# A change to a kernel

A Trainium2 kernel in Tile. Each change is traced through the code before it is run; then its result is given, and at the end why.

## The inputs

From the reference program:

~~~python
D_MODEL = 2048
BATCH = 1
SEQ = 256
DEPTH = 2
SSM_WIDTH = D_MODEL // 2
SSM_GROUP = 16
SSM_GROUPS = SSM_WIDTH // SSM_GROUP
SSM_STATE = 64
ATTN_WIDTH = D_MODEL - SSM_WIDTH
HEAD_DIM = 64
ATTN_HEADS = ATTN_WIDTH // (2 * HEAD_DIM)
MIX_WIDTH = SSM_WIDTH + ATTN_WIDTH
IN_WIDTH = 2 * SSM_WIDTH + 4 * ATTN_WIDTH
ROPE_THETA = 10000.0
Q_BLOCK = 128
NORM_EPS = 1e-6
DT_MIN = 1e-3
DT_MAX = 1e-1
DEPTH_2 = 1
CHUNK = 64
PLE_DIM = 256
RW_HEADS = 16
RW_HEAD_DIM = 64
RW_WIDTH = RW_HEADS * RW_HEAD_DIM
RW_DECAY_LORA = 64
RW_A_LORA = 64
RW_GATE_LORA = 160
RW_GN_EPS = 64e-5
RW_COLS = 3 * RW_WIDTH + RW_DECAY_LORA + RW_A_LORA + RW_GATE_LORA
RW_SPLITS = (RW_WIDTH, 2 * RW_WIDTH, 3 * RW_WIDTH, 3 * RW_WIDTH + RW_DECAY_LORA, 3 * RW_WIDTH + RW_DECAY_LORA + RW_A_LORA)
MLA_HEADS = 8
MLA_Q_RANK = 512
MLA_KV_RANK = 512
MLA_NOPE = 128
MLA_ROPE = 64
MLA_V = 128
MLA_COLS = MLA_Q_RANK + MLA_KV_RANK + MLA_ROPE
ROPE_BASE = 10000.0
GATE_COLS = 2 * D_MODEL
D_FF = 5632
def setup_inputs(seed=0):
    out = dict(first_inputs(seed))
    for name, value in second_inputs(seed + 1).items():
        if name != "x":
            out[name + "_2"] = value
    return out
def setup_inputs(seed=0):
    import zlib
    import numpy as np
    out = dict(_drawn_inputs(seed))
    spreads = {}
    factors = {'norm_g': 6.398,
     'ssm_a_re': 64.0,
     'ssm_a_im': 58.544,
     'ssm_b_re': 64.0,
     'ssm_b_im': 64.0,
     'ssm_c_re': 64.0,
     'ssm_c_im': 64.0,
     'ssm_log_step': 64.0,
     'b_glu': 8.0,
     'lam_q1': 3.916,
     'lam_k1': 8.0,
     'lam_q2': 8.0,
     'sub_g': 8.0,
     'rw_w2_2': 28.853,
     'rw_lnx_w_2': 32.752,
     'rw_lnx_b_2': 34.368,
     'mla_q_norm_2': 8.0,
     'mla_kv_norm_2': 8.0,
     'post_mix_norm_2': 3.713,
     'pre_ffn_norm_2': 3.775,
     'conv_b_2': 3.839,
     'post_ffn_norm_2': 18.195,
     'ple_norm_2': 23.62,
     'rw_k_k_2': 3.755,
     'rw_k_a_2': 2.902,
     'rw_r_k_2': 2.995}
    for name, (base, spread) in spreads.items():
        noise = np.random.default_rng([zlib.crc32(name.encode()), seed]).standard_normal(out[name].shape)
        drawn = base * np.exp(spread * noise) if base else spread * noise
        out[name] = __import__('jax').numpy.asarray(drawn.astype(out[name].dtype))
    for name, factor in factors.items():
        out[name] = (out[name] * factor).astype(out[name].dtype)
    return out
~~~

## The kernel

This version passes the check below. Parts that the changes do not touch are left out, as marked.

~~~python
import math
from contextlib import ExitStack, nullcontext
import concourse.bass as bass
import concourse.tile as tile
from concourse import mybir
from concourse.masks import make_identity
F32 = mybir.dt.float32
F32R = mybir.dt.float32r
I32 = mybir.dt.int32
AF = mybir.ActivationFunctionType
ALU = mybir.AluOpType
AX = mybir.AxisListType
# ... lines 13 to 16 left out
NEG = -1e30
KB = 2
class Net:
# ... lines 20 to 26 stand in the diff
        self.wraw = pool("wraw", b["raw"])
# ... lines 28 to 34 stand in the diff
        self.side = iter(())
        self.lanes = [[], [], []]
        self.due = self.side_due = 0.0
# ... lines 38 to 40 left out
        pool, tag, bufs = self.slots
# ... lines 42 to 48 left out
    def hold(self, ins, back=2):
        if self.hist:
            self.tc.add_manual_dep(ins.ins, self.hist[max(0, len(self.hist) - 1 - back)], mybir.DependencyInfo(
                mybir.DependencyClass.Sync, mybir.DependencyReason.DATA), reason="hold")
# ... lines 53 to 60 stand in the diff
        return self.small["th"].tile([128, 128], F32, tag="th", name=name)
    def ty(self, name, n):
        return self.small["ty"].tile([128, 16], F32, tag="ty", name=name)[:, :n]
    def ty2(self, name):
        return self.small["ty"].tile([128, 2, 2, 32], F32, tag="ty2", name=name, bufs=3)
    def thn(self, name, n):
        return self.th(name)[:, :n]
    def bank(self, name):
        return self.aux.tile([128, 512], F32, tag="aux", name=name)
# ... lines 70 to 78 left out
    def split(self, hi, lo, src):
        self.nc.scalar.copy(hi, src)
        self.nc.vector.tensor_sub(lo, src, hi)
    def vectors(self, pool, name, specs):
        nc = self.nc
        t = self.th("vecs")
# ... lines 85 to 88 left out
        ps = self.bank("vecs_ps")
# ... lines 90 to 107 left out
        while any(c is chain for lane in self.lanes for c in lane):
            self.step()
    def start(self, chain, lane=0):
        self.lanes[lane].append(chain)
        return chain
    def rsqrt(self, dst, src, scale, eps, n):
        nc = self.nc
        v = (self.ty if n <= 16 else self.thn)("rs_v", n)
        t = (self.ty if n <= 16 else self.thn)("rs_t", n)
        nc.vector.tensor_scalar(v, src, scale, eps, op0=ALU.mult, op1=ALU.add)
        nc.vector.tensor_scalar(t.bitcast(I32), v.bitcast(I32), 1, None, op0=ALU.logical_shift_right)
        nc.vector.tensor_scalar(dst.bitcast(I32), t.bitcast(I32), -1.0, float(0x5F3759DF), op0=ALU.mult, op1=ALU.add)
        for _ in range(3):
            nc.vector.tensor_mul(t, dst, dst)
            nc.vector.scalar_tensor_tensor(t, t, -0.5, v, op0=ALU.mult, op1=ALU.mult)
            nc.vector.scalar_tensor_tensor(dst, t, 1.5, dst, op0=ALU.add, op1=ALU.mult)
    def sincos(self, sin, cos, cm1, ang, n, eng):
        nc = self.nc
        k = self.th("sc_k")[:, :n]
        t = self.th("sc_t")[:, :n]
        M = 12582912.0
        eng.tensor_scalar(k, ang, 1.0 / (2 * math.pi), M, op0=ALU.mult, op1=ALU.add)
# ... lines 130 to 143 left out
        eng.tensor_scalar(cos, k, 1.0, None, op0=ALU.add)
    def gemm(self, xh, xl, w, blocks, feat, evac, outer=False, pair=False, before=None, rate=1.0):
# ... lines 146 to 152 left out
        for bi, k0 in order:
            nw, src = blocks[bi]
            if bi not in pts:
                pts[bi] = [self.acc.tile([128, 512], F32, tag="acc", name="acc") for _ in range(2 if not feat or nw > 256 else 1)]
# ... lines 157 to 165 left out
    def product(self, xh, xl, kt, k0, nk, nw, src, feat, pts, fresh=False):
        nc = self.nc
        raw = self.wraw.tile([128, KB, 512], F32, tag="wraw", name="wraw")
        hi = self.whi.tile([128, KB, 512], F32R, tag="whi", name="whi")
        lo = self.wlo.tile([128, KB, 512], F32R, tag="wlo", name="wlo")
        src(self, raw, k0, nk)
# ... lines 172 to 175 left out
        nc.scalar.copy(hi[:, :nk, :nw], raw[:, :nk, :nw])
        nc.vector.tensor_sub(lo[:, :nk, :nw], raw[:, :nk, :nw], hi[:, :nk, :nw])
        if feat:
            fs = [slice(f * 128, min(nw, f * 128 + 128)) for f in range((nw + 127) // 128)]
            def mul(i, f, w, x, stop=False):
                o = pts[f // 2][:fs[f].stop - fs[f].start, (f % 2) * 256:(f % 2) * 256 + 256]
                first = k0 + i == 0 and f % 2 == 0 and w is hi and x is xh
                return nc.tensor.matmul(o, w[:, i, fs[f]], x[k0 + i], start=first, stop=stop, skip_group_check=True)
            if fresh:
                for i in range(nk):
                    for w in (hi, lo):
                        for f in range(len(fs)):
                            mul(i, f, w, xh)
                for i in range(nk):
                    for f in range(len(fs)):
                        mm = mul(i, f, hi, xl, k0 + i == kt - 1)
            else:
                for i in range(nk):
                    for f in range(len(fs)):
                        mul(i, f, hi, xh)
                        mul(i, f, hi, xl)
                        mm = mul(i, f, lo, xh, k0 + i == kt - 1)
        else:
            for i in range(nk):
                k = k0 + i
                st, sp = k == 0, k == kt - 1
                for t in range(2):
                    o = pts[t][:, :nw]
                    tsl = slice(t * 128, t * 128 + 128)
                    nc.tensor.matmul(o, xh[k][:, tsl], hi[:, i, :nw], start=st, stop=False)
                    nc.tensor.matmul(o, xh[k][:, tsl], lo[:, i, :nw], start=False, stop=False)
                    mm = nc.tensor.matmul(o, xl[k][:, tsl], hi[:, i, :nw], start=False, stop=sp)
        self.hist.append(mm.ins.name)
    @staticmethod
    def cols(w, c0, nw=512):
        def src(self, raw, k0, nk):
# ... lines 212 to 218 left out
    def setup(self):
        nc, cp, I = self.nc, self.cp, self.I
# ... lines 221 to 225 left out
        with self.tc.high_priority():
            self.v1 = self.vectors(cp, "v1", [("c", fr(I["c"]), 16), ("b_ada", fr(I["b_ada"]), 96)])
            c = self.v1["c"]
            th = self.th("cth")[:, :16]
# ... lines 230 to 232 left out
    def rotations(self):
        nc, cp, I = self.nc, self.cp, self.I
# ... lines 235 to 246 left out
        fl = lambda t: t[:].rearrange("p a b -> p (a b)")
        self.sincos(fl(self.sin), fl(self.cos), None, ang.rearrange("p a b -> p (a b)"), 128, nc.vector)
    def setup_first(self):
        nc, I = self.nc, self.I
        V = lambda nm: [self.cf.tile([128, 16], F32, name=f"{nm}{l}") for l in range(2)]
        self.scl, self.shf, self.gate = V("scl"), V("shf"), V("gate")
# ... lines 253 to 278 left out
        nc, I, cp = self.nc, self.I, self.cp
# ... lines 280 to 284 left out
        nc, I, cp = self.nc, self.I, self.cp
# ... lines 286 to 291 left out
        ps = self.bank("dskip_ps")
# ... lines 293 to 295 left out
    def mod_block(self, l, c0, gap, dst, rows_ps=None):
        nc = self.nc
        tag = "mod_acc2" if rows_ps is not None and c0 // 512 % 2 else "mod_acc"
        acc = self.cf.tile([128, 1024], F32, tag=tag, name="mod_acc")
# ... lines 300 to 302 left out
        for k in range(16):
            raw = self.wraw.tile([128, KB, 512], F32, tag="wraw", name="wada")
# ... lines 305 to 339 left out
        ps = self.bank("mod_ps")
# ... lines 341 to 351 left out
        pts = [[self.acc.tile([128, 512], F32, tag="acc", name="acc") for _ in range(2)] for _ in blocks]
# ... lines 353 to 402 left out
            self.nc.gpsimd.tensor_add(s["acc"], s["acc"], sq)
# ... lines 404 to 413 left out
        ps = self.bank("sum_ps")
# ... lines 415 to 424 left out
        ps = self.bank("spread")
# ... lines 426 to 442 left out
        return self.nc.vector.scalar_tensor_tensor(lo, x, g, hi, op0=ALU.mult, op1=ALU.subtract)
    def rstd(self, x, name, n=D, eps=EPS):
        nc = self.nc
        ss = self.ty("ss", 2)
        for t in range(2):
            junk = self.big("junk") if n > 512 else self.t2("junk")
# ... lines 449 to 452 left out
    def feat_pair(self, name, kt=16):
        hs, ls = [], []
        for p in range(0, kt, 8):
            h, lo = self.big(name + "h", F32R), self.big(name + "l", F32R)
# ... lines 457 to 464 left out
    def s5_scalars(self):
        nc, cp, I, eng = self.nc, self.cp, self.I, self.nc.gpsimd
# ... lines 467 to 484 left out
        ps = self.bank("s5_t")
# ... lines 486 to 489 left out
        re, im, x, th = (par[:, i, :] for i in range(4))
        T = lambda nm: sc(64)
# ... lines 492 to 513 left out
        t1, t2 = T("s5t1"), T("s5t2")
# ... lines 515 to 544 left out
    def s5_maps(self, l, out):
        nc, I = self.nc, self.I
# ... lines 547 to 575 left out
        for blk in range(8):
            P0 = blk * 4
            b = bt[:, :, P0:P0 + 4, :]
            vt = self.tmp("s5v", "ta")[:].rearrange("p (a i P r q) -> p a i P r q", a=2, i=2, P=4, r=4)
# ... lines 580 to 618 left out
    def s5_chain(self, l, uT, maps, hs, ls):
        nc = self.nc
        wts, kc, cT = maps
        X = self.X[:]
# ... lines 623 to 628 left out
        for q in range(4):
            P0 = q * 8
            for i in range(2):
                ps = self.bank("s5g")
                for p in range(8):
                    P = P0 + p
# ... lines 635 to 650 left out
        def powers(blk):
            P0 = blk * 4
            vt = self.tmp("s5vw", "ta")[:].rearrange("p (a i P w q) -> p a i P w q", a=2, i=2, P=4, w=4)
# ... lines 654 to 669 left out
        for grp in range(2):
            yt = self.big("s5y")
            yg = yt[:, :1024].rearrange("p (b j c) -> p b j c", b=4, j=4)
            yf = yt[:, 1024:].rearrange("p (b r c) -> p b r c", b=4, r=4)
            for bb in range(4):
# ... lines 675 to 679 left out
                T = self.toep[blk % 2]
# ... lines 681 to 701 left out
    def rope(self, dst, src, which, t, n):
# ... lines 703 to 706 left out
        a = self.t1("ropea")[:].rearrange("p (n d) -> p n d", d=32)[:, :n]
        b = self.t1("ropeb")[:].rearrange("p (n d) -> p n d", d=32)[:, :n]
# ... lines 709 to 725 left out
    def diff_attention(self, qT, kT, v, nlam, sg, zd, hs, ls):
# ... lines 727 to 729 left out
        def scores(u):
# ... lines 731 to 733 left out
            mx = self.ty("da_mx", 4)
            p = self.t2("da_p")
# ... lines 736 to 739 left out
            for m in range(2):
                nc.vector.tensor_tensor_reduce(p[m], sps[m][:, :n], self.tri[:, 256 - n:], 1.0, -3e38,
                                               ALU.add, ALU.max, mx[:, m:m + 1])
# ... lines 743 to 745 left out
            rr = self.ty("da_r", 2)
            nc.vector.reciprocal(rr, mx[:, 2:4])
            nc.gpsimd.tensor_scalar(p[1], p[1], rr[:, 1:2], nlam[:, 0:1], op0=ALU.mult, op1=ALU.mult)
            nc.vector.scalar_tensor_tensor(p[0], p[0], rr[:, 0:1], p[1], op0=ALU.mult, op1=ALU.add)
            units[u] = p[0]
        def weights(u):
# ... lines 752 to 756 left out
            wT = self.t1("da_wT")
            nc.scalar.copy(wT[:, :n], tps[:, :n])
            units[u] = wT, tps
        def values(u):
            h, t = u // 2, u % 2
            wT, tps = units.pop(u)
            if u % 4 == 0:
                pairs[h // 2] = self.t2("da_y"), self.ty("da_ss", 4)
            yk, ss = pairs[h // 2]
# ... lines 766 to 770 left out
            junk = self.th("da_j")
            nc.scalar.activation(junk[:], yk[:, a * 128:a * 128 + 128], AF.Square, accum_out=ss[:, a:a + 1])
        def gated(p):
            yk, ss = pairs.pop(p)
            r = self.ty("da_rs", 4)
            self.rsqrt(r, ss, 1.0 / 128, EPS, 4)
            y = yk[:].rearrange("p (a e) -> p a e", a=4)
            nc.gpsimd.tensor_mul(y, y, r.unsqueeze(2).to_broadcast([128, 4, 128]))
            za = self.t2("za")
# ... lines 780 to 803 left out
    def layer(self, l, xr, R, kept, maps):
        nc, I = self.nc, self.I
# ... lines 806 to 812 left out
        lv = self.t1("lv")[:].rearrange("p (a b) -> p a b", a=4)
# ... lines 814 to 816 left out
        for i in range(2):
            nc.vector.tensor_tensor_reduce(lv[:, 2 * i, :], lv[:, 2 * i, :], lv[:, 2 * i + 1, :], 1.0, 0.0,
                                           ALU.mult, ALU.add, ld[:, i:i + 1])
# ... lines 820 to 824 left out
        scl, shf, gate = self.scl[l], self.shf[l], self.gate[l]
# ... lines 826 to 844 left out
        gh, gl = self.feat_pair("g", 8)
        chain = self.start(self.s5_chain(l, uT, maps, gh, gl))
        zd = self.dram.tile([2, 4, 128, 512], F32, name=f"z{l}")
# ... lines 848 to 854 stand in the diff
            return ev
        self.gemm(xh, xl, w, self.blocks(w, 1024, 2048), True, ev_z(0))
        self.gemm(xh, xl, w, self.blocks(w, 5120, 6144), True, ev_z(1))
# ... lines 858 to 860 left out
        v = [v_t[:, :1024], v_t[:, 1024:]]
        def ev_qk(dst):
# ... lines 863 to 869 stand in the diff
            return ev
        def ev_v(bi, pts):
# ... lines 872 to 880 left out
        yh, yl = self.feat_pair("ys", 8)
# ... lines 882 to 890 left out
        def ev_gb(bi, pts):
            for f in range(4):
# ... lines 893 to 895 left out
                nc.vector.scalar_tensor_tensor(chunked(k), byrow(k), 1.0, chunked(k), op0=ALU.add, op1=ALU.mult)
# ... lines 897 to 908 left out
        sq = self.misc[:, 1024:] if l == 0 else self.big("sq")[:]
        wo = I["w_out"][l]
        def rows(c0):
            def src(self, raw, k0, nk):
                r0 = k0 * 128
                nc.sync.dma_start(raw[:, :nk, :], wo[r0:r0 + nk * 128, c0:c0 + 512].rearrange("(k p) f -> p k f", p=128))
            return 512, src
        new = [self.big(f"xn{t}") for t in range(2)]
        ss = [self.sums() for _ in range(l + 1)]
        keep = self.dram.tile([8, 128, 512], F32, name="xk") if l == 0 else None
# ... lines 919 to 925 stand in the diff
                    k, cs = 2 * p + a, slice(a * 256, a * 256 + 256)
                    nc.vector.scalar_tensor_tensor(out[:, cs], pts[i][:, cs], gate[:, k:k + 1], old[:, cs], op0=ALU.mult, op1=ALU.add)
                for n, s in enumerate(ss):
                    q = sq[:, n * 512:n * 512 + 512] if p == 0 else self.t2("sq")[:]
                    if n == 0:
                        nc.scalar.activation(q, out, AF.Square)
                    else:
                        for a in range(2):
                            cs = slice(a * 256, a * 256 + 256)
                            nc.scalar.activation(q[:, cs], out[:, cs], AF.Square, scale=self.v1["final_g"][:, 2 * p + a:2 * p + a + 1])
# ... lines 936 to 944 left out
        return new, ss, keep, maps
    def first(self):
        nc, I = self.nc, self.I
# ... lines 948 to 950 left out
        self.X = self.cf.tile([128, 2, 32, 64], F32, name="X")
# ... lines 952 to 966 left out
        for l in range(2):
            with self.tc.high_priority():
                R = self.spread(r)
                if l == 0:
                    Rs = self.misc[:, 1536:1792]
                    nc.vector.tensor_copy(Rs, R)
                    R = Rs
            xr, ss, kept, maps = self.layer(l, xr, R, kept, maps)
            if l == 0:
                with self.tc.high_priority():
                    r = self.sum_end(ss[0], 1.0 / D, EPS, "r1")
        return xr, ss
    def scaled(self, dst, ps, R):
        n, m = ps.shape[0], ps.shape[1] // 256
        v = lambda a: a.rearrange("p (a t) -> p a t", a=m)
# ... lines 982 to 988 stand in the diff
            nc.scalar.mul(di, zi, self.omu[:, F + i:F + i + 1])
            nc.vector.scalar_tensor_tensor(di[:, 1:], zi[:, :255], self.mu[:, F + i:F + i + 1], di[:, 1:],
                                           op0=ALU.mult, op1=ALU.add)
    def rw_setup(self):
        nc, I, cs = self.nc, self.I, self.cs
# ... lines 994 to 1001 left out
        nc.vector.tensor_scalar(ka[:], self.rv["rw_k_a_2"], -1.0, 1.0, op0=ALU.mult, op1=ALU.add)
# ... lines 1003 to 1006 left out
        t = self.th("mu_last")
        nc.sync.dma_start(t[:1, 64:96], I["rw_mu_2"][0:1, 3328:])
        nc.vector.memset(t[:1, :64], 0.0)
        ps = self.bank("mu_ps")
# ... lines 1011 to 1013 left out
        nc.vector.tensor_scalar(self.omu[:], mu[:], -1.0, 1.0, op0=ALU.mult, op1=ALU.add)
# ... lines 1015 to 1026 left out
    def rw_lora(self, xh, xl, w, before, norming):
# ... lines 1028 to 1032 left out
        def src(self, raw, k0, nk):
            rows = w[k0 * 128:(k0 + nk) * 128, :].rearrange("(k p) f -> p k f", p=128)
            for o, c, n in ((0, 3072, 256), (256, 4384, 64), (320, 3328, 32)):
                nc.sync.dma_start(raw[:, :nk, o:o + n], rows[:, :, c:c + n])
        def ev(bi, pts):
            self.finish(norming)
            self.shift_mix(wg, pts[0][:], 24)
            z, part = self.t1("ml_kf"), slice(64, 96)
            self.scaled(z[:96, :], pts[1][:96, 0:256], self.R2)
            nc.scalar.mul(g1[part, :], z[part, :], self.omu[part, 26:27])
            nc.vector.scalar_tensor_tensor(g1[part, 1:], z[part, :255], self.mu[part, 26:27], g1[part, 1:], op0=ALU.mult, op1=ALU.add)
            nc.scalar.activation(wa[:64], wa[:64], AF.Tanh)
            for g in (g0, g1[part, :]):
                nc.scalar.activation(g, g, AF.Tanh, scale=0.5)
                nc.vector.tensor_scalar(g, g, 0.5, 0.5, op0=ALU.mult, op1=ALU.add)
            self.start(keys(z))
        def keys(kf):
# ... lines 1050 to 1052 left out
            x = self.t1("ml_kr")[:].rearrange("p (t n) -> p t n", t=2)
# ... lines 1054 to 1063 left out
    def rw_parts(self, at, vt):
        big = lambda name, n: self.cs.tile([128, n], F32, tag=name, name=name, bufs=2)[:]
        h = lambda i: at[:, i * 512:i * 512 + 512]
        return dict(
            Q=big("rw_Q", 2048).rearrange("p (h c m) -> p h c m", h=4, c=4),
            BT=big("rw_BT", 1024).rearrange("p (F c m) -> p F c m", F=2, c=4),
            SV=big("rw_SV", 1024).rearrange("p (c h v) -> p c h v", c=4, h=4),
# ... lines 1071 to 1077 stand in the diff
        rv, rc, wl = self.rv, self.rc, self.wl
        Q, BT, SV, PC, RB, U64 = (m[n] for n in ("Q", "BT", "SV", "PC", "RB", "U64"))
        part = lambda i: at[:, i * 512:i * 512 + 512].rearrange("p (F t) -> p F t", F=2)
        r, k, kkr, vb = (part(i) for i in range(4))
        fl = lambda a: a.rearrange("p F t -> p (F t)")
        bones, reset = rc[:, 0:128], rc[:, 128:384]
        pair_mask = [rc[:, 384 + 128 * o:512 + 128 * o] for o in range(2)]
# ... lines 1085 to 1095 stand in the diff
            nc.tensor.matmul(ps[:, i * 256:i * 256 + 256], bones, sq[:, i * 256:i * 256 + 256], start=True, stop=True)
        nc.vector.tensor_scalar(fl(vb), ps[:], 1e-24, None, op0=ALU.max)
        nc.scalar.activation(fl(vb), fl(vb), AF.Sqrt)
        nc.vector.reciprocal(fl(vb), fl(vb))
        nc.vector.tensor_mul(fl(kkr), fl(kkr), fl(vb))
        pw, pa = self.bank("rw_pw"), self.bank("rw_pa")
        for i in range(2):
            F = 2 * u + i
            Fs = slice(F * 128, F * 128 + 128)
# ... lines 1105 to 1107 left out
        BK = m["bk"].rearrange("p (F c m) -> p F c m", F=2, c=4)
        for i in range(2):
            F = 2 * u + i
            L, a = self.t1("rw_L"), self.t1("rw_a")
            nc.scalar.activation(L[:], pw[:, i * 256:i * 256 + 256], AF.Tanh, bias=rv["rw_w0_2"][:, F:F + 1], scale=0.5)
            nc.scalar.activation(a[:], pa[:, i * 256:i * 256 + 256], AF.Tanh, bias=rv["rw_a0_2"][:, F:F + 1], scale=0.5)
            nc.vector.tensor_scalar(L[:], L[:], 1.0, None, op0=ALU.add)
            nc.vector.tensor_tensor_scan(L[:], reset, L[:], 0.0, ALU.mult, ALU.add)
            eL = self.t2("rw_eL")[:, :260].rearrange("p (c t) -> p c t", c=4)
# ... lines 1117 to 1119 left out
            en = self.t1("rw_en")
            nc.scalar.activation(en[:], L[:], AF.Exp, scale=C0)
            km = self.t1("rw_m")
            nc.vector.tensor_scalar(km[:], a[:], rv["rw_k_a_2"][:, F:F + 1], rv["ka1"][:, F:F + 1], op0=ALU.mult, op1=ALU.add)
            pool.tensor_mul(k[:, i, :], k[:, i, :], km[:])
            nc.vector.tensor_scalar(a[:], a[:], 0.5, 0.5, op0=ALU.mult, op1=ALU.add)
            nc.vector.tensor_mul(a[:], a[:], kkr[:, i, :])
            yield
            c4 = lambda t: t.rearrange("p (c t) -> p c t", c=4)
            for o in range(2):
                q4 = Q[rows[o], 2 * i + o]
                ca, cr = rows[o], rows[1 - o]
                nc.vector.scalar_tensor_tensor(q4[:, :, ca], c4(kkr[rows[o], i, :]), -1.0, eL[rows[o], :, 0:64], op0=ALU.mult, op1=ALU.mult)
# ... lines 1133 to 1135 left out
            nc.vector.scalar_tensor_tensor(r[:, i, :], r[:, i, :], rv["rw_r_k_2"][:, F:F + 1], k[:, i, :], op0=ALU.mult, op1=ALU.mult)
            yield
        ps = self.bank("rw_vt")
# ... lines 1139 to 1150 left out
        nc.vector.tensor_mul(fl(vb), pb[:], fl(v))
# ... lines 1152 to 1161 left out
        fc = lambda a: a.rearrange("p (F c m) -> p F c m", F=2, c=4)
        bc = lambda a, n: a.unsqueeze(1).to_broadcast([a.shape[0], 4, n])
# ... lines 1164 to 1211 left out
        ps = self.bank("rw_in")
# ... lines 1213 to 1225 left out
        yield
    def rw_chunks(self, u, lora, m, oh, ol):
# ... lines 1228 to 1235 stand in the diff
            t, cc = c // 2, c % 2
            pq = self.bank("rw_pq")
# ... lines 1238 to 1241 left out
            rp = self.th("rw_rp")
# ... lines 1243 to 1253 left out
            if c < 3:
# ... lines 1255 to 1258 left out
                new = self.th("rw_st")
# ... lines 1260 to 1270 left out
                nc.tensor.matmul(pq[rows[1 - o], qo(o, i)], RB[rows[o], i, c, :], SV[rows[o], c, h, :],
                                 start=False, stop=True, skip_group_check=True)
# ... lines 1273 to 1301 stand in the diff
            for t in range(2):
                nc.tensor.transpose(ps[:, i * 256 + t * 128:i * 256 + t * 128 + 128],
                                    yt[:, t * 256 + i * 128:t * 256 + i * 128 + 128], self.ident[:])
# ... lines 1305 to 1312 stand in the diff
    def mla_input(self, xh, xl, w, i):
        nc = self.nc
        g = self.rv[("mla_q_norm_2", "mla_kv_norm_2")[i]]
        hl = self.big("mla_c", F32R)
        hs = [hl[:, i * 256:i * 256 + 256] for i in range(4)]
        ls = [hl[:, 1024 + i * 256:1024 + i * 256 + 256] for i in range(4)]
        def ev(bi, pts):
# ... lines 1320 to 1326 stand in the diff
            self.rsqrt(rs, ss, 1.0 / 512, EPS, 2)
            nc.vector.tensor_mul(rs, rs, self.r2)
            for t in range(2):
                x = self.t2("ml_x")
# ... lines 1331 to 1333 left out
        def turn(xn):
            yield
            yield
            for k0 in range(0, 4, 2):
# ... lines 1338 to 1342 left out
                for k in (k0, k0 + 1):
                    f = self.t1("ml_f")
# ... lines 1345 to 1350 left out
    def mla_heads(self, ops):
        nc, I = self.nc, self.I
        def heads(w3, h0, nh, o, m):
            def src(self, raw, k0, nk):
                for i in range(nk):
                    nc.sync.dma_start(raw[:, i, :].rearrange("p (h m) -> p h m", h=nh),
# ... lines 1357 to 1366 left out
                    self.copy(dst[:, o:o + 512], pts[i][:])
            return ev
# ... lines 1369 to 1375 stand in the diff
        def ev_v(bi, pts):
            for t in range(2):
# ... lines 1378 to 1387 left out
    def mla_attention(self, qn, kn, vm, qp, hs, ls):
# ... lines 1389 to 1391 left out
        def scores(u):
# ... lines 1393 to 1399 left out
            p, mx = self.t1("ml_p")[:, :n], self.ty("ml_mx", 4)
            nc.vector.tensor_tensor_reduce(p, sp[:, :n], self.chm[:, 256 - n:], 1.0, -3e38, ALU.add, ALU.max, mx[:, 0:1])
# ... lines 1402 to 1406 left out
        def weights(u):
# ... lines 1408 to 1412 left out
            wT = self.t1("ml_wT")
# ... lines 1414 to 1430 left out
    def product_sums(self, xh, xl, w, gain, tail=8):
        nc = self.nc
        y = [self.big(f"py{t}") for t in range(2)]
        acc = self.big("py_sq")
        s = self.sums()
# ... lines 1436 to 1442 stand in the diff
                for a in range(2):
                    cs = slice(a * 256, a * 256 + 256)
# ... lines 1445 to 1448 left out
        I = self.I
# ... lines 1450 to 1454 left out
    def ffn(self, uh, ul, before, R):
        nc, I, cw = self.nc, self.I, self.cw
        w = I["w_up_2"][0]
        fh, fl = self.feat_pair("ff", 40)
        t = self.big("ffx", F32R)
        fh += [t[:, i * 256:i * 256 + 256] for i in range(4)]
        fl += [t[:, 1024 + i * 256:1280 + i * 256] for i in range(4)]
        gt = {}
        def conv(dst, ps, f):
            nc.scalar.activation(dst, ps, AF.Identity, bias=cw[:, 3, f:f + 1], scale=cw[:, 2, f:f + 1])
            nc.vector.scalar_tensor_tensor(dst[:, 1:], ps[:, :255], cw[:, 1, f:f + 1], dst[:, 1:], op0=ALU.mult, op1=ALU.add)
            nc.vector.scalar_tensor_tensor(dst[:, 2:], ps[:, :254], cw[:, 0, f:f + 1], dst[:, 2:], op0=ALU.mult, op1=ALU.add)
        def ev(bi, pts):
            self.finish(self.norming)
            j, val = bi // 2, bi % 2
            for i in range(2):
                g = self.t2("ffg") if not val else None
                z = self.fs.tile([128, 512], F32, tag="fz", name="fz", bufs=2)[:]
                self.scaled(z, pts[i][:], R)
                for a in range(2):
# ... lines 1475 to 1480 left out
                    else:
                        y = self.t1("ffv")
                        conv(y[:], ps, 44 + f)
                        nc.gpsimd.tensor_mul(y[:], y[:], gt.pop(f))
                        self.split(fh[f], fl[f], y[:])
# ... lines 1486 to 1488 left out
        self.gemm(uh, ul, w, bl, True, ev, before=before)
        return fh, fl
# ... lines 1491 to 1500 left out
        ps = self.bank("pT")
# ... lines 1502 to 1506 left out
    def embed(self):
        nc, I = self.nc, self.I
        hs, ls = self.emb
        ed = self.dram.tile([256, D], F32, name="ed")
        def ev(bi, pts):
            for t in range(2):
                e = self.t2("e")
# ... lines 1514 to 1518 left out
    def mixers(self, xr, ss):
        nc, I, w = self.nc, self.I, self.I["w_in_2"][0]
        gain = self.ty("gain2", 16)
# ... lines 1522 to 1529 left out
        def norms():
            for _ in range(2):
                yield
            ps = [self.sum_matmul(s) for s in ss]
            yield
            w = self.ty("rw", 4)
            nc.vector.tensor_scalar(w[:, 0:2], ps[0], 1.0 / D, EPS, op0=ALU.mult, op1=ALU.add)
            nc.vector.tensor_scalar(w[:, 2:4], ps[1], 1.0 / D, None, op0=ALU.mult)
            nc.vector.scalar_tensor_tensor(w[:, 2:4], w[:, 0:2], EPS, w[:, 2:4], op0=ALU.mult, op1=ALU.add)
# ... lines 1539 to 1553 left out
        self.rw_setup()
        gd = self.dram.tile([16, 128, 512], F32, name="gd")
# ... lines 1556 to 1562 stand in the diff
            self.gemm(xh, xl, w, [self.cols(w, 4448 + 512 * b) for b in bl], True, ev, rate=1.0)
        at, vt = {}, {}
        def rk(u):
            def src(self, raw, k0, nk):
                for a in range(2):
                    c = a * 1024 + u * 256
                    nc.sync.dma_start(raw[:, :nk, a * 256:a * 256 + 256],
# ... lines 1570 to 1575 left out
        def vv(u):
            t = self.big("rw_v")
            vt[u] = vt[u + 1] = t
# ... lines 1579 to 1584 left out
        lora = self.rw_lora(xh, xl, w, before, norming)
        mem = {}
        def unit(u):
            mem[u] = self.rw_parts(at[u], vt[u])
            yield from self.rw_keys(u, at[u], vt[u][:, u % 2 * 512:u % 2 * 512 + 512].rearrange("p (F t) -> p F t", F=2), lora, mem[u])
            last.append(self.start(self.rw_chunks(u, lora, mem[u], rh, rl), 1))
# ... lines 1591 to 1614 left out
        mix = [self.big(f"mix{t}") for t in range(2)]
        oh, ol = self.feat_pair("mix")
        def ev_b(which):
# ... lines 1618 to 1624 stand in the diff
                        nc.vector.scalar_tensor_tensor(m, g[:], 1.0, pts[i][:], op0=ALU.add, op1=ALU.mult)
                    else:
                        nc.vector.scalar_tensor_tensor(g[:], g[:], 1.0, pts[i][:], op0=ALU.add, op1=ALU.mult)
                        nc.gpsimd.tensor_add(m, m, g[:])
                        for a in range(2):
                            k, cs = 2 * p + a, slice(a * 256, a * 256 + 256)
                            nc.scalar.mul(oh[k], m[:, cs], 0.5)
                            nc.vector.scalar_tensor_tensor(ol[k], m[:, cs], 0.5, oh[k], op0=ALU.mult, op1=ALU.subtract)
# ... lines 1633 to 1641 left out
        return *self.product_sums(oh, ol, I["w_out_2"][0], self.gains["post_mix_norm_2"]), kept
    def second(self, xr, ss):
        nc, I = self.nc, self.I
        with self.tc.tile_pool(name="cs", bufs=1) as self.cs:
            self.scope = self.cs
            y, s, kept = self.mixers(xr, ss)
        with self.tc.tile_pool(name="fs", bufs=1) as self.fs:
# ... lines 1649 to 1659 left out
            old = self.fetch(kept, "xm")
# ... lines 1661 to 1663 left out
            s8, fx = self.slots, (self.fs, "fx", 4)
            self.slots = fx
            uh, ul = self.feat_pair("uf")
            self.slots = s8
            g = self.gains["pre_ffn_norm_2"]
            sums, sqs = self.bank("sum_ps"), {}
            def pair(p):
                h = self.xpair(y, p)
                if p == 0:
                    with self.tc.high_priority():
                        for k in range(2):
                            x = self.xtile(y, k)
                            nc.vector.tensor_mul(x, x, self.Rp)
                            nc.vector.tensor_add(x, x, self.xtile(old, k))
                            self.head = self.gain_tile(uh[k], ul[k], x, g[:, k:k + 1])
                else:
# ... lines 1680 to 1684 left out
                    nc.gpsimd.tensor_add(h, h, self.xpair(old, p))
                    for k in range(2 * p, 2 * p + 2):
                        self.gain_tile(uh[k], ul[k], self.xtile(y, k), g[:, k:k + 1])
                sq = self.t2("sq")
                nc.scalar.activation(sq[:], h, AF.Square)
                sqs[p] = self.fold(sq)
# ... lines 1691 to 1700 left out
            def norm_ffn():
                yield
                self.sum_tokens(sums, sqs[7], False, True)
                r = self.ty("rf", 2)
# ... lines 1705 to 1707 left out
            fh, fl = self.ffn(uh, ul, before, Rf)
            self.slots = fx
            y, s = self.product_sums(fh, fl, I["w_down_2"][0], self.gains["post_ffn_norm_2"], 6)
            self.slots = s8
            R = self.spread(self.sum_end(s, 1.0 / D, EPS, "pf_r"))
# ... lines 1713 to 1724 left out
            def before(k0, nk):
                p = k0 // 2
                h = self.xpair(y, p)
                old = self.t2("xold")
                self.hold(nc.sync.dma_start(old[:], kf[p]))
                for a in range(2):
                    k, cs = k0 + a, slice(a * 256, a * 256 + 256)
                    nc.vector.tensor_mul(h[:, cs], h[:, cs], R)
                    nc.gpsimd.tensor_add(h[:, cs], h[:, cs], old[:, cs])
# ... lines 1734 to 1739 left out
            ss = [self.ty("ess", 8) for _ in range(2)]
            n = 256
            bl = [(c, 512) for c in range(0, D - 512, 512)] + [(D - 512, n), (D - 256, n)]
            def gated(bi, t, ps, e, th):
                c0, n = bl[bi]
                cs = slice(c0, c0 + n)
                nc.scalar.activation(th[:, :n], ps[:, :n], AF.Tanh, scale=0.5)
                nc.vector.scalar_tensor_tensor(e[:, :n], th[:, :n], 1.0, e[:, :n], op0=ALU.add, op1=ALU.mult)
                nc.scalar.activation(th[:, :n], e[:, :n], AF.Square, accum_out=ss[t][:, bi:bi + 1])
                (nc.gpsimd if n < 512 else nc.vector).tensor_mul(y4[t][:, cs], e[:, :n], gb[:, cs])
            def embedded(bi, t):
                c0, n = bl[bi]
                e = self.t2("e")
                self.hold(nc.sync.dma_start(e[:, :n], self.ed[t * 128:(t + 1) * 128, c0:c0 + n]))
                return e
            def ev(bi, pts):
                for t in range(2):
                    gated(bi, t, pts[t], embedded(bi, t), self.t2("eth"))
# ... lines 1758 to 1762 left out
            for slots in (s8, fx):
# ... lines 1764 to 1766 left out
            self.slots = s8
# ... lines 1768 to 1788 left out
            pts = [self.acc.tile([128, 512], F32, tag="acc", name="acc") for _ in range(2)]
            for k0 in range(0, 16, 4):
                raw = self.wraw.tile([128, KB, 512], F32, tag="wraw", name="wraw")
# ... lines 1792 to 1799 left out
    def run(self):
# ... lines 1801 to 1803 left out
        with pool(name="cf", bufs=1) as self.cf:
            self.scope = self.cf
            self.setup_first()
            x, ss = self.first()
# ... lines 1808 to 1832 left out
def build(tc, I, out, tap=None):
# ... lines 1834 to 1850 left out
~~~

## The check

Each version is built for the chip and then run in the instruction-level simulator with its race detector on. The run must end, and the outputs must be finite and agree with the reference within bounds. A version can fail by a data race, a semaphore race, a deadlock, NaN or inf, wrong values, a read of memory that it has not written, or a refusal by the build. The simulator fills memory that was never written with NaN and refuses most reads of bytes that still belong to an earlier tile. Tile gives a tile its slot at its first write; tiles of one tag take their slots in the order in which the code first writes them, while other ready work may be reordered; a deadlock over slots is found when the kernel is built.

## Change 1, to the kernel above

~~~diff
--- before.py
+++ after.py
@@ -20,7 +20,7 @@
     def __init__(self, ctx, tc, I, out, tap=None, bufs=None):
         self.ctx, self.tc, self.nc, self.I, self.out = ctx, tc, tc.nc, I, out
         self.tap_fn = tap
-        b = dict(raw=4, hi=3, lo=3, s8=11, acc=4, aux=4, t2=4, te=2, t1=4, th=5, ty=16)
+        b = dict(raw=4, hi=3, lo=3, s8=11, acc=4, aux=4, t2=5, t1=6, th=5, ty=16)
         b.update(bufs or {})
         pool = lambda n, k, **kw: ctx.enter_context(tc.tile_pool(name=n, bufs=k, **kw))
         self.cp = pool("cp", 1)
@@ -28,7 +28,7 @@
         self.whi = pool("whi", b["hi"])
         self.wlo = pool("wlo", b["lo"])
         self.slots = (pool("s8", b["s8"]), "s8", b["s8"])
-        self.small = {k: pool(k, b[k]) for k in ("t2", "te", "t1", "th", "ty")}
+        self.small = {k: pool(k, b[k]) for k in ("t2", "t1", "th", "ty")}
         self.acc = pool("acc", b["acc"], space=PSUM)
         self.aux = pool("aux", b["aux"], space=PSUM)
         self.flip = 0
@@ -53,8 +53,6 @@
         return ins
     def t2(self, name):
         return self.small["t2"].tile([128, 512], F32, tag="t2", name=name)
-    def te(self, name):
-        return self.small["te"].tile([128, 512], F32, tag="te", name=name)
     def t1(self, name):
         return self.small["t1"].tile([128, 256], F32, tag="t1", name=name)
     def th(self, name):
@@ -848,7 +846,7 @@
         def ev_z(which):
             def ev(bi, pts):
                 for i in range(2):
-                    th, z = self.te("th"), self.te("z")
+                    th, z = self.t2("th"), self.t2("z")
                     nc.scalar.activation(th[:], pts[i][:], AF.Tanh, scale=0.5)
                     nc.vector.scalar_tensor_tensor(z[:], th[:], 1.0, pts[i][:], op0=ALU.add, op1=ALU.mult)
                     nc.sync.dma_start(zd[which, bi * 2 + i], z[:])
@@ -863,7 +861,7 @@
             def ev(bi, pts):
                 rt = []
                 for t in range(2):
-                    rr = self.te("roped")
+                    rr = self.t2("roped")
                     self.rope(rr[:].rearrange("p (n d) -> p n d", d=64), pts[t][:].rearrange("p (n d) -> p n d", d=64), 0, t, 8)
                     rt.append(rr[:])
                 self.to_feat(dst[:, bi * 4:bi * 4 + 4, :], rt, 4)
@@ -919,7 +917,7 @@
         def ev_o(bi, pts):
             for i in range(2):
                 p = bi * 2 + i
-                old = self.te("xold")
+                old = self.t2("xold")
                 self.hold(nc.sync.dma_start(old[:], kept[p]), 4)
                 out = self.xpair(new, p)
                 for a in range(2):
@@ -982,7 +980,7 @@
         return self.nc.vector.tensor_mul(v(dst), v(ps), R[:n].unsqueeze(1).to_broadcast([n, m, 256]))
     def shift_mix(self, dst, ps, F):
         nc = self.nc
-        z = self.te("z")[:, :ps.shape[1]]
+        z = self.t2("z")[:, :ps.shape[1]]
         self.scaled(z, ps, self.R2)
         for i in range(ps.shape[1] // 256):
             zi, di = z[:, i * 256:i * 256 + 256], dst[:, i * 256:i * 256 + 256]
@@ -1071,7 +1069,7 @@
             PC=self.cs.tile([128, 2, 4], F32, tag="rw_PC", name="rw_PC", bufs=2)[:],
             RB=h(2).rearrange("p (F c m) -> p F c m", F=2, c=4),
             U64=h(1).rearrange("p (F c m) -> p F c m", F=2, c=4),
-            vb=h(3).rearrange("p (F t) -> p F t", F=2), bk=vt[:, 1024:])
+            vb=h(3).rearrange("p (F t) -> p F t", F=2), bk=vt[:, 1024:], y=h(0), q=h(1), f=h(2))
     def rw_keys(self, u, at, v, lora, m):
         nc, pool = self.nc, self.nc.gpsimd
         wa = lora[0]
@@ -1085,11 +1083,11 @@
         level = lambda i: rc[:, 608 + 32 * i:640 + 32 * i]
         C0 = 0.5 * math.exp(-0.5)
         rows = [slice(0, 64), slice(64, 128)]
-        sq = self.t2("rw_sq")
+        sq = fl(vb)
         for i in range(2):
             F = 2 * u + i
             nc.scalar.mul(kkr[:, i, :], k[:, i, :], rv["rw_k_k_2"][:, F:F + 1])
-        nc.scalar.activation(sq[:], fl(kkr), AF.Square)
+        nc.scalar.activation(sq, fl(kkr), AF.Square)
         yield
         ps = self.bank("rw_ss")
         for i in range(2):
@@ -1228,8 +1226,8 @@
         nc = self.nc
         Q, BT, SV, PC, RB, U64, vb = (m[n] for n in ("Q", "BT", "SV", "PC", "RB", "U64", "vb"))
         rows = [slice(0, 64), slice(64, 128)]
-        yt = self.t2("rw_y")
-        ys = yt[:].rearrange("p (t h v) -> p t h v", t=2, h=4)
+        yt = m["y"]
+        ys = yt.rearrange("p (t h v) -> p t h v", t=2, h=4)
         st = None
         h4 = lambda a: a.rearrange("p (F v) -> p F v", F=2)
         for c in range(4):
@@ -1273,29 +1271,28 @@
             for o in range(2):
                 self.copy(ys[rows[cc], t, o::2, :], h4(pq[rows[1 - o], o * 128:o * 128 + 128]))
             yield
-        self.start(self.rw_out(u, lora, yt, vb, oh, ol), 2)
-    def rw_out(self, u, lora, yt, vb, oh, ol):
+        self.start(self.rw_out(u, lora, m, oh, ol), 2)
+    def rw_out(self, u, lora, m, oh, ol):
         nc, pool = self.nc, self.nc.gpsimd
         rv, wl = self.rv, self.wl
         _, g0, g1 = lora
+        yt, sq, f, vb = (m[n] for n in ("y", "q", "f", "vb"))
         fl = lambda a: a.rearrange("p F t -> p (F t)")
-        y8 = yt[:].rearrange("p (h v) -> p h v", h=8)
+        y8 = yt.rearrange("p (h v) -> p h v", h=8)
         mean, ss, rs = self.ty("gn_m", 8), self.ty("gn_s", 8), self.ty("gn_r", 8)
         b64 = lambda a: a.unsqueeze(2).to_broadcast([128, 8, 64])
         nc.vector.tensor_reduce(mean, y8, AX.X, ALU.add)
         nc.vector.tensor_scalar(mean, mean, 1.0 / 64, None, op0=ALU.mult)
         nc.vector.tensor_sub(y8, y8, b64(mean))
         yield
-        sq = self.t2("gn_q")
-        nc.scalar.activation(sq[:], yt[:], AF.Square)
+        nc.scalar.activation(sq, yt, AF.Square)
         yield
-        nc.vector.tensor_reduce(ss, sq[:].rearrange("p (h v) -> p h v", h=8), AX.X, ALU.add)
+        nc.vector.tensor_reduce(ss, sq.rearrange("p (h v) -> p h v", h=8), AX.X, ALU.add)
         self.rsqrt(rs, ss, 1.0 / 64, 64e-5, 8)
         nc.vector.tensor_mul(y8, y8, b64(rs))
         for _ in range(4):
             yield
         ps, pg = self.bank("gn_t"), self.bank("gn_g")
-        f = self.t2("gn_f")
         for i in range(2):
             F = 2 * u + i
             fs = slice(i * 256, i * 256 + 256)
@@ -1305,8 +1302,8 @@
             nc.tensor.matmul(pg[:, fs], wl[:, 1024 + F * 128:1024 + F * 128 + 128], g0, start=True, stop=False)
             nc.tensor.matmul(pg[:, fs], self.g2b[:, F * 128:F * 128 + 128], g1, start=False, stop=True)
             nc.scalar.activation(f[:, fs], ps[:, fs], AF.Identity, bias=rv["rw_lnx_b_2"][:, F:F + 1], scale=rv["rw_lnx_w_2"][:, F:F + 1])
-        pool.tensor_add(f[:], f[:], fl(vb))
-        nc.vector.tensor_mul(f[:], f[:], pg[:])
+        pool.tensor_add(f, f, fl(vb))
+        nc.vector.tensor_mul(f, f, pg[:])
         for i in range(2):
             self.split(oh[2 * u + i], ol[2 * u + i], f[:, i * 256:i * 256 + 256])
         yield
@@ -1320,7 +1317,7 @@
             ss, rs = self.ty("ml_s", 2), self.ty("ml_r", 2)
             xn = []
             for t in range(2):
-                junk = self.te("ml_j")
+                junk = self.t2("ml_j")
                 nc.scalar.activation(junk[:], pts[t][:], AF.Square, accum_out=ss[:, t:t + 1])
             for _ in range(2):
                 nc.vector.tensor_mul(ss, ss, self.r2)
@@ -1369,7 +1366,7 @@
         def ev_qp(bi, pts):
             rt = []
             for t in range(2):
-                rr = self.te("roped")
+                rr = self.t2("roped")
                 self.rope(rr[:].rearrange("p (n d) -> p n d", d=64), pts[t][:].rearrange("p (n d) -> p n d", d=64), 1, t, 8)
                 rt.append(rr[:])
             self.to_feat(qp, rt, 4)
@@ -1436,7 +1433,7 @@
         def ev(bi, pts):
             for i in range(2):
                 p = bi * 2 + i
-                q = acc[:, :512] if p == 0 else self.te("sq")[:]
+                q = acc[:, :512] if p == 0 else self.t2("sq")[:]
                 nc.scalar.activation(q, pts[i][:], AF.Square)
                 self.sum_add(s, q, p >= tail)
                 out = self.xpair(y, p)
@@ -1556,7 +1553,7 @@
         def gates(*bl):
             def ev(bi, pts):
                 for i in range(2):
-                    g = self.te("gate")
+                    g = self.t2("gate")
                     self.scaled(g[:], pts[i][:], self.R2)
                     nc.scalar.activation(g[:], g[:], AF.Tanh, scale=0.5)
                     nc.sync.dma_start(gd[bl[bi] * 2 + i], g[:])
@@ -1618,7 +1615,7 @@
             def ev(bi, pts):
                 for i in range(2):
                     p = bi * 2 + i
-                    g = self.te("gate")
+                    g = self.t2("gate")
                     self.hold(nc.sync.dma_start(g[:], gd[which * 8 + p]))
                     m = self.xpair(mix, p)
                     if which == 0:
~~~

### Trace

1. Hunks in order.
 - Pool budget: `t2` 4→5, `te` (2) dropped, `t1` 4→6. The `te` pool and its helper go.
 - `ev_z`, `ev_qk`, `ev_o`, `shift_mix`, `mla_input`, `ev_qp`, `product_sums`, `gates` and `ev_b` take their [128, 512] scratch from tag `t2`.
 - `rw_parts` gains `y=h(0)`, `q=h(1)`, `f=h(2)`, views of the `at` tile.
 - `rw_keys`: `sq` becomes `fl(vb)`, columns 1536..2047 of `at`.
 - `rw_chunks`: `yt` becomes `m["y"]`, columns 0..511.
 - `rw_out`: receives `m`; `yt`, `sq`, `f` and `vb` are columns 0, 512, 1024 and 1536 onward, 512 wide each.

2. Space. A [128, 512] F32 tile is 2048 bytes per partition and a [128, 256] one is 1024. Dropping two `te` slots gives back 4096. One more `t2` costs 2048 and two more `t1` cost 2048, so the net is 0 bytes. PSUM pools are untouched.

3. Names. The printed `self.te(` calls are `th`, `z`, `roped`, `xold`, `z` in `shift_mix`, `ml_j`, `roped` in `ev_qp`, `sq`, and `gate` twice. Each has a matching hunk. In `rw_keys`, `fl` and `vb` are both bound above `sq = fl(vb)`. In `rw_out`, `fl` is defined after the unpack but used only later. `yt`, `sq` and `f` are now access patterns, and every use drops `[:]` or slices them directly. The new keys `y`, `q`, `f` collide with no existing key, since `Q` is upper case.

4. Does the early Square destroy anything in part 3 of `at`? `rk(u)` fills two 512-column halves from `c = a * 1024 + u * 256`, which are r and k. Its evacuation is not printed, but the first printed write of `vb` in the earlier form was a full overwrite, `nc.vector.tensor_scalar(fl(vb), ps[:], 1e-24, ...)`, before any read of it in `rw_keys`. The new order is Square into `vb`, two `bones` matmuls reading columns 0..255 and 256..511 of it, then that tensor_scalar overwriting it. It reads all of `ps`, so it follows both matmuls through data. All 512 columns are written before being read, so no NaN enters here.

5. Are the operands legal? `at` feeds `RB`, which a matmul pairs with `SV`, an F32 tile, so moving `sq` from an F32 tile to `at` fits the same `bones` pairing. Square is ScalarE SBUF to SBUF. In `rw_out`, `pool.tensor_add(f, f, fl(vb))` has only SBUF operands, as GpSimd needs. `nc.vector.tensor_mul(f, f, pg[:])` has one PSUM input, within the Trainium skill's PSUM page limit of one PSUM tensor input per VectorE instruction.

6. Is r still needed when `ys` overwrites columns 0..511? `unit(u)` runs `yield from self.rw_keys(...)` to its end before `self.start(self.rw_chunks(...), 1)`. `rw_chunks` receives `m` and unpacks `Q, BT, SV, PC, RB, U64, vb`. `Q`, `BT`, `SV` and `PC` are own `cs` tiles; `U64` is h(1), `RB` h(2), `vb` h(3). None is h(0). Reads of r lie earlier in code and Tile orders the overwrite behind them.

7. Is `y` fully written? For c=0: t=0, cc=0, rows 0..63, heads 0,2 and then 1,3. c=1 fills rows 64..127 of t=0. c=2 and c=3 do t=1. That is 128 partitions by 512 columns, complete before `tensor_reduce(mean, y8, ...)`, since `rw_out` starts after the loop.

8. Do `q` over `U64` and `f` over `RB` hit live data? The last printed read of `RB` is the matmul `RB[rows[o], i, c, :]` at c=3. `rw_out(u)` is started only after that loop, so both are dead in code order, and Tile tracks the write-after-read on the tile. Another unit has its own `at[u]`. In `rw_out`, `sq` is read by the reduce into `ss`, `f` is written per 256 columns by the activation, then combined with `vb` at h(3). The four regions are disjoint.

9. Does `at[u]` now hold its `s8` slot longer and close a slot cycle? Before, the last accessor was the read of `vb` in `pool.tensor_add`. Now the last are the `split` reads of `f`, a few lines later with no `yield` between. No new big tile's first write can fall in that gap, as the lines between allocate none.

10. Can five `t2` slots deadlock where 4+2 did not? A cycle needs, in code order, a sixth first write while five tiles still have later accesses. Most former `te` users live inside one `ev` call: `ev_z` holds two, `roped` two until `to_feat`, `gate`, `z` and `ml_j` one each; an `sq` that `product_sums` takes with `p >= tail` lives on until `sum_end`. So the question is what suspended chains hold at that moment.

11. Mixers, the crowded part. Printed chain tiles of `t2` there: `rw_eL`, one at a time, held across the yield inside the `i` loop; `ml_x`, two per `mla_input`, kept by `turn`. The former `rw_y`, held over the yields of `rw_chunks` and into `rw_out`, and `rw_sq`, `gn_q`, `gn_f` are gone. Worst printed sum with `ev_qp`: eL 1 + ml_x 2 + roped 2 = 5. With a second `mla_input` evacuation while the first `turn` still holds: 2 + 1 + 2 = 5, `ml_j` being dead before its `ml_x` pair is complete. Both fit. Whether the first `turn` really overlaps is in omitted lines.

12. First layers. `s5_chain` prints `bank`, `tmp` and `big` scratch, not `t2`, so `ev_z` and `roped` meet an almost empty tag. `diff_attention` holds `da_p`, `da_y` and `za`, which lived with four slots. The printed `ev_gb` takes no former `te` tile. `ev_o` needs the attention output as its operand, and its Square follows the last read of `old`.

13. Later phases. `pair` and `ffg` used `t2` with four slots already; no former `te` user is inside `ffn`'s `ev`. `product_sums` adds its `sq` tiles after the ffn gemm has popped its `gt`. `t1` only gains slots.

14. `hold` on `xold` and `gate`: it adds a dependence on a product already listed in `self.hist`, hence earlier in code. It delays the first write but points backward, so it cannot form a cycle by itself.

15. Weighing. No printed line reads unwritten or live bytes, the space is equal, and the operands are legal. The riskiest new access is `ys` over r in h(0), closed by `yield from self.rw_keys(...)` preceding `self.start(self.rw_chunks(...), 1)`. The residual doubt is a slot deadlock on `t2`, where the printed peak is exactly five and some chain scheduling is omitted. The forecast is a pass.

Verdict before the run: it passes the check (chance of passing: 80 in 100).

### Result

The version passed the check.

## Why change 1 passed

A near version deadlocked:

~~~text
DeadlockException: Deadlock detected!
Tile da_p_5062 (needed by I-5065, InstCustomDveAnt from kernel.py::741) is waiting for a slot of tag 't2' of pool 't2' (bufs=3); all of that tag's slots are held by da_y_4791, da_y_5002, za_5024.
Tile whi_5915 (needed by I-5921, InstTensorCopy from kernel.py::176) is waiting for a slot of tag 'whi' (without tag= or offset=, a tile's tag is its name) of pool 'whi' (bufs=3); all of that tag's slots are held by whi_5773, whi_5826, whi_5870.
[cut]
~~~

From that version to this one (the hunks that bear on the fault; 18 others are left out):

~~~diff
--- before.py
+++ after.py
@@ -21,5 +21,5 @@
         self.ctx, self.tc, self.nc, self.I, self.out = ctx, tc, tc.nc, I, out
         self.tap_fn = tap
-        b = dict(raw=4, hi=3, lo=3, s8=11, acc=4, aux=4, t2=3, te=2, t1=6, th=5, ty=16)
+        b = dict(raw=4, hi=3, lo=3, s8=11, acc=4, aux=4, t2=5, t1=6, th=5, ty=16)
         b.update(bufs or {})
         pool = lambda n, k, **kw: ctx.enter_context(tc.tile_pool(name=n, bufs=k, **kw))
~~~

The place that the message names is tag `t2` in `diff_attention`. `values` takes `self.t2("da_y")` at every fourth unit, and `gated` later pops that tile and takes `self.t2("za")`. `scores` takes `self.t2("da_p")`.

The near version's message counts what is live together: `da_y_4791`, `da_y_5002` and `za_5024` hold all three slots while `da_p_5062` waits. That is 3 + 1 = 4 tiles. The near version's budget line has `t2=3, te=2`; the passing one has `t2=5`. The kernel before the change had `t2=4`, as many as that group, and it passed with the same lines.

The deciding rule comes from the message and from Tile's slot order: with every slot of a tag held by tiles that still have accesses to come, a new tile's first write waits. The second wait, `whi_5915`, is likely the weight stream stalled on the same cycle; the message is cut, so the full chain is not shown.

Five slots leave one beyond that group of four. The former `te` users now share the tag, and the pass shows that they fit in this schedule. No run of `t2=4` with the merged tag is shown. Dropping two `te` slots (4096 bytes) pays for one more `t2` (2048) and two more `t1` (2048).

On a chip. No chip run of this version is shown, and a pass in the simulator leaves that open.

The trace in hindsight. The forecast was right. Step 12 decided it, with "which lived with four slots", but it did not count the tiles that the message shows together: two `da_y`, one `za` and one `da_p`, four in all.

Step 9's reason does not hold: "No new big tile's first write can fall in that gap, as the lines between allocate none". A slot comes at the first write, not at the call, and `self.split(oh[2 * u + i], ol[2 * u + i], ...)` writes in that gap while reading `f` in `at[u]`. Where `rh` and `rl` are made is left out, so the printed code does not show whether that is their first write.

Step 11's sums of five rest on left-out scheduling. The pass settles both doubts for the built schedule.

To carry over. When scratch tags are merged or resized, count for each chain the tiles alive at once, including a previous pair still being finished beside the next. Count slots from first writes, not from the `tile()` calls.
